# A change to a kernel

A Trainium2 kernel in Tile for eight cores. Each change is traced through the code before it is run; then its result is given, and at the end why.

## The inputs

From the reference program:

~~~python
D_MODEL = 1024
BATCH = 1
SEQ = 1024
DEPTH = 1
N_MIXERS = 2
N_META = 16
FOX_HEADS = 16
FOX_HEAD_DIM = D_MODEL // FOX_HEADS
FOX_Q_BLOCK = 128
HGRN_EXPAND = 128
HGRN_HEADS = D_MODEL // HGRN_EXPAND
HGRN_DK = HGRN_EXPAND
HGRN_DV = D_MODEL // HGRN_HEADS
HGRN_CHUNK = 64
FFN_HIDDEN = -(-8 * D_MODEL // (3 * 256)) * 256
N_FOX = (DEPTH + N_MIXERS - 1) // N_MIXERS
N_HGRN = DEPTH // N_MIXERS
EPS = 1e-6
kernel_name = "fox_hgrn2_interleaved_meta_trunk"
_drawn_inputs = setup_float32
def setup_float32(seed: int = 0) -> dict:
    key = jax.random.key(0)
    ks = jax.random.split(key, 18)
    D = D_MODEL
    nrm = lambda k, shape, fan: jax.random.normal(k, shape, jnp.float32) * fan ** -0.5
    gain = lambda k, shape: 1.0 + 0.02 * jax.random.normal(k, shape, jnp.float32)
    return {
        "x": jax.random.normal(ks[0], (BATCH, SEQ, D), jnp.float32),
        "meta_tokens": jax.random.normal(ks[1], (N_META, D), jnp.float32),
        "attn_norm": gain(ks[2], (DEPTH, D)),
        "ffn_norm": gain(ks[3], (DEPTH, D)),
        "final_norm": gain(ks[4], (D,)),
        "fox_w_in": nrm(ks[5], (N_FOX, D, 4 * D + FOX_HEADS), D),
        "fox_b_f": jax.random.uniform(ks[6], (N_FOX, FOX_HEADS), jnp.float32, 1.0, 4.0),
        "fox_q_norm": gain(ks[7], (N_FOX, FOX_HEAD_DIM)),
        "fox_k_norm": gain(ks[8], (N_FOX, FOX_HEAD_DIM)),
        "fox_w_out": nrm(ks[9], (N_FOX, D, D), D),
        "hgrn_w_in": nrm(ks[10], (N_HGRN, D, 4 * D), D),
        "hgrn_lower_bounds": 0.1 * jax.random.normal(ks[11], (DEPTH, D), jnp.float32),
        "hgrn_g_norm": gain(ks[12], (N_HGRN, HGRN_DV)),
        "hgrn_w_out": nrm(ks[13], (N_HGRN, D, D), D),
        "ffn_w_in": nrm(ks[14], (DEPTH, D, 2 * FFN_HIDDEN), D),
        "ffn_w_out": nrm(ks[15], (DEPTH, FFN_HIDDEN, D), FFN_HIDDEN),
    }
def setup_float32(seed=0):
    import zlib
    import numpy as np
    out = dict(_drawn_inputs(seed))
    spreads = {}
    factors = {'meta_tokens': 3.561,
     'attn_norm': 8.0,
     'ffn_norm': 4.117,
     'final_norm': 2.873,
     'fox_q_norm': 8.0,
     'fox_k_norm': 8.0}
    for name, (base, spread) in spreads.items():
        noise = np.random.default_rng([zlib.crc32(name.encode()), seed]).standard_normal(out[name].shape)
        drawn = base * np.exp(spread * noise) if base else spread * noise
        out[name] = __import__('jax').numpy.asarray(drawn.astype(out[name].dtype))
    for name, factor in factors.items():
        out[name] = (out[name] * factor).astype(out[name].dtype)
    return out
def setup_inputs():
    return {k: jnp.asarray(v).astype(jnp.bfloat16) for k, v in setup_float32(0).items()}
~~~

## The kernel

This version passes the check below. Lines that stand in the diff are not repeated here, as marked.

~~~python
import concourse.bass as bass
import concourse.tile as tile
from concourse import mybir
from concourse.kernels.custom_comms.operand import DstId, remote_transfer
from concourse.libnrt import PhysicalAddress, get_dma_mask_from_physical, logical_to_physical_core_id
BF, F16, F32 = mybir.dt.bfloat16, mybir.dt.float16, mybir.dt.float32
ACT = mybir.ActivationFunctionType
ALU = mybir.AluOpType
AX = mybir.AxisListType
D = 1024
KT = 8
NT = 8
HID = 2816
HB = 22
# ... lines 15 to 20 stand in the diff
    nc = tc.nc
    pid = nc.sync.partition_id()
    x = ins["x"][0]
    meta = ins["meta_tokens"]
    w_in = ins["fox_w_in"][0]
    out = outs[0][0]
    cpool = tc.sbuf_pool(name="const", bufs=1)
    work = tc.sbuf_pool(name="work", bufs=2)
    pp = tc.psum_pool(name="psum", bufs=1)
# ... lines 30 to 62 stand in the diff
        wfi, wfo, wo = {}, [], []
        def load_wfi(b):
            if b < 20:
                for a, o in enumerate((0, HID)):
                    t = cp.tile([128, KT, 512], BF, name="w8", tag="w8", bufs=16)
                    nc.sync.dma_start(out=t[:], in_=wfi_src[:, :, o + b * 128:o + b * 128 + 512])
                    for j in range(4):
                        wfi[a, b + j] = (t, j * 128)
                return
            t = cp.tile([128, KT, 512], BF, name="w8", tag="w8", bufs=16)
            for a, o in enumerate((0, HID)):
                nc.sync.dma_start(out=t[:, :, a * 256:(a + 1) * 256], in_=wfi_src[:, :, o + 20 * 128:o + 22 * 128])
                for j in range(2):
                    wfi[a, 20 + j] = (t, a * 256 + j * 128)
        def load_rows(src, lst, b, e):
# ... lines 78 to 87 stand in the diff
        xown = cp.tile([128, D], BF, name="xown")
        nc.sync.dma_start(out=xown[:], in_=x[bass.ds(pid * 128, 128), :])
        gffn = cp.tile([128, D], BF, name="gffn")
        nc.sync.dma_start(out=gffn[:], in_=ins["ffn_norm"][0:1, :].broadcast_to([128, D]))
        for b in range(4, HB, 4):
            load_wfi(b)
        gfin = cp.tile([128, D], BF, name="gfin")
# ... lines 95 to 105 stand in the diff
        nc.gpsimd.memset(neg_f[:], -1.0 / CS)
        upper = cp.tile([128, 128], F32, name="upper")
        nc.gpsimd.affine_select(out=upper[:], in_=neg_f[:], pattern=[[1, 128]], compare_op=ALU.is_ge,
                                fill=0.0, base=0, channel_multiplier=-1)
        zero_f = cp.tile([128, 128], F32, name="zero_f")
        nc.gpsimd.memset(zero_f[:], 0.0)
# ... lines 112 to 127 stand in the diff
        logf = cp.tile([128, 2, 9], F32, name="logf")
        pre = cp.tile([128, 2, 10], F32, name="pre")
        nc.vector.memset(pre[:, :, 0], 0.0)
        cneg = cp.tile([128, 2, 9], F32, name="cneg")
        vaug = cp.tile([128, 9, 130], BF, name="vaug")
        nc.vector.memset(vaug[:, :, 64:65], 1.0)
        qk = cp.tile([128, 9, 4, 72], F16, name="qk")
        nc.gpsimd.memset(qk[:, :, 0:2, 64:66], 0.0)
        nc.gpsimd.memset(qk[:, :, 0:2, 66:69], CS)
        nc.gpsimd.memset(qk[:, :, 2:4, 64:66], CS)
        kgain = cp.tile([128, 1], F32, name="kgain")
        nc.gpsimd.memset(kgain[:], 1.0)
        wg = cp.tile([128, KT, 514], F16, name="wg", tag="wg_hy")
        def gains(dst):
# ... lines 142 to 217 stand in the diff
            la = wk.tile([128, 2, 5], F32, name="la", tag="la", bufs=2)
            nc.scalar.activation(out=la[:, :, 0:n], in_=z, func=ACT.Abs)
            nc.scalar.activation(out=la[:, :, 0:n], in_=la[:, :, 0:n], func=ACT.Exp, scale=-1.0)
            nc.scalar.activation(out=la[:, :, 0:n], in_=la[:, :, 0:n], func=ACT.Ln, bias=1.0)
            nc.vector.scalar_tensor_tensor(out=logf[:, :, lo:i + 1], in0=z, scalar=0.0, in1=la[:, :, 0:n], op0=ALU.min, op1=ALU.subtract)
            for h in range(2):
                nc.vector.tensor_tensor_scan(out=pre[:, h, lo + 1:i + 2], data0=ones_f[:, 0:n], data1=logf[:, h, lo:i + 1],
                                             initial=pre[:, h, lo:lo + 1], op0=ALU.mult, op1=ALU.add)
        def a_cumsum(lo, i):
            pc = bank()
            pcv = pc[:, 0:18].rearrange("p (h a) -> p h a", h=2)[:, :, lo:i + 1]
            nc.tensor.matmul(pcv, lhsT=upper[:], rhs=logf[:, :, lo:i + 1], start=True, stop=False)
            nc.tensor.matmul(pcv, lhsT=neg_f[:], rhs=pre[:, :, lo:i + 1], start=False, stop=True)
            kc = [qk[:, lo:i + 1, 2:4, 66 + lv].rearrange("p a h -> p h a") for lv in range(3)]
            cn = cneg[:, :, lo:i + 1]
            nc.vector.tensor_copy(kc[0], pcv)
            nc.vector.tensor_tensor(out=kc[1], in0=pcv, in1=kc[0], op=ALU.subtract)
            nc.vector.tensor_tensor(out=cn, in0=pcv, in1=kc[0], op=ALU.subtract)
            nc.vector.tensor_tensor(out=kc[2], in0=cn, in1=kc[1], op=ALU.subtract)
        def a_kTm():
            nc.vector.scalar_tensor_tensor(out=kgain[0:64, :], in0=gqk[:, 0:1], scalar=0.125, in1=gqk[:, 1:2], op0=ALU.mult, op1=ALU.mult)
            pt = bank(F16)
            for h in range(2):
                nc.tensor.transpose(pt[0:NA, h * 16:(h + 1) * 16], qk[0:16, 0, 2 + h, 0:NA], ident[0:16, 0:16])
            nc.vector.tensor_scalar(out=kTm[0:NA].rearrange("p h t -> p (h t)"), in0=pt[0:NA, 0:32], scalar1=kgain[0:NA, :], scalar2=None, op0=ALU.mult)
        def a_qT(g, h):
# ... lines 244 to 260 stand in the diff
                i = t0 + j
                nc.tensor.matmul(pm[:, j * 16:(j + 1) * 16], lhsT=qT[h][:, i * 128:(i + 1) * 128], rhs=kTm[:, h, :], start=True, stop=True)
            nc.vector.reduce_max(mx[:, 0:nt, 0], pm[:, 0:nt * 16].rearrange("p (j k) -> p j k", k=16), axis=AX.X)
            yield
            for j in range(nt):
                i = t0 + j
                n = (i + 1) * 128
                lq = qT[h][:, i * 128:(i + 1) * 128]
                for a in range(0, n, 512):
                    e = min(n, a + 512)
                    b = bank()
                    nc.tensor.matmul(b[:, 0:e - a], lhsT=lq, rhs=kT[h][:, a:e], start=True, stop=e != n)
                    if e == n:
                        nc.tensor.matmul(b[:, e - a - 128:e - a], lhsT=identb[:], rhs=mqk[:], start=False, stop=True)
                    nc.vector.reduce_max(mx[:, j, 1 + a // 512:2 + a // 512], b[:, 0:e - a], axis=AX.X)
                    yield
            m = wk.tile([128, 4], F32, name="m", tag="m", bufs=2)
            nc.vector.reduce_max(m[:, 0:nt], mx[:, 0:nt, 0:2 + t0 // 4], axis=AX.X)
            nm = wk.tile([128, 4, 2], F16, name="nm", tag="nm", bufs=2)
            nc.vector.tensor_scalar(out=nm[:, 0:nt, 0], in0=m[:, 0:nt], scalar1=-1.0 / CS, scalar2=None, op0=ALU.mult)
            nc.vector.scalar_tensor_tensor(out=nm[:, 0:nt, 1], in0=m[:, 0:nt], scalar=-1.0 / CS, in1=nm[:, 0:nt, 0], op0=ALU.mult, op1=ALU.subtract)
            yield
# ... lines 283 to 289 stand in the diff
            po = bank(F32, "po", 2)
            pov = po[:].rearrange("p (i n) -> p i n", n=128)
            qc = qT[h][:, t0 * 128:t0 * 128 + W]
            n_left = [nt + t0 * nt + nt * (nt + 1) // 2]
            def pv(parts):
                for (j, w, q0, off) in parts:
                    kp = w.shape[0]
                    for i4 in range(q0 // 128, nt):
                        n_left[0] -= 1
                        nc.tensor.matmul(pov[:, i4, 0:65], lhsT=w[:, off + i4 * 128 - q0:off + i4 * 128 - q0 + 128],
                                         rhs=vaug[0:kp, j, v0:v0 + 65], start=(j == 0 and i4 == 0), stop=(n_left[0] == 0))
            b = bank()
            nc.tensor.matmul(b[0:16, 0:W], lhsT=kTm[:, h, :], rhs=qc, start=True, stop=True)
            pTm = wk.tile([16, 512], BF, name="pTm", tag="pTm", bufs=2)
            nc.scalar.activation(out=pTm[:, 0:W], in_=b[0:16, 0:W], func=ACT.Exp)
            todo = [[(0, pTm, 0, 0)]]
            yield
            per = 512 // W
            groups = [tuple(range(j, j + per)) for j in range(0, t0, per)]
            groups += [(t0,), (t0 + 1, t0 + 3), (t0 + 2,)] if nt == 4 else [(t0, t0 + 1)]
            for grp in groups:
                b = bank()
                off, parts = 0, []
                pT = wk.tile([128, 512], BF, name="pT", tag="pT", bufs=6)
# ... lines 314 to 326 stand in the diff
                yield
            for t in todo:
                pv(t)
                yield
            assert n_left[0] == 0
            dcol, d0 = (64, 0) if h == 0 else (0, 1)
            rd = wk.tile([128, 4], F32, name="rd", tag="rd", bufs=2)
            nc.vector.reciprocal(rd[:, 0:nt], pov[:, 0:nt, dcol])
            for i4 in range(nt):
                i = t0 + i4
                nc.vector.scalar_tensor_tensor(out=obuf[:, i, 64 * h:64 * h + 64], in0=pov[:, i4, d0:d0 + 64], scalar=rd[:, i4:i4 + 1],
                                               in1=sig[:, i, 64 * h:64 * h + 64], op0=ALU.mult, op1=ALU.mult)
            yield
        def o_transpose(c):
# ... lines 341 to 416 stand in the diff
            inc = cc.remote_dma_broadcast_einops(orow[:], oT[:].rearrange("p (s t) -> p s t", s=8), remote_sem=recv, rearrange="R p S t -> S p R t")
            cc.wait_inc(recv, inc, acquire=[orow[:]])
        hy = cp.tile([128, 2, 2, 512], F32, name="hy", tag="wg_hy")
        h1, y = hy[:, 0], hy[:, 1]
        hg = cp.tile([128, 2, 512], BF, name="hg", tag="qT0")
        hfT = cp.tile([128, KT, 128], F16, name="hfT", tag="qT1")
        ss2 = cp.tile([128, 4], F32, name="ss2")
        rr = cp.tile([128, 4], F32, name="rr")
        def square(src, k):
            jk = wk.tile([128, 512], BF, name="jk2", tag="jk2", bufs=1)
            nc.scalar.activation(out=jk[:, 0:src.shape[1]], in_=src, func=ACT.Square, accum_out=ss2[:, k:k + 1])
        def fold(k, init):
            nc.vector.tensor_scalar(out=rr[:, k:k + 1], in0=ss2[:, k:k + 1], scalar1=1.0 / D, scalar2=init, op0=ALU.mult, op1=ALU.add)
        def root(k):
            nc.scalar.activation(out=rr[:, k:k + 1], in_=rr[:, k:k + 1], func=ACT.Sqrt)
            nc.vector.reciprocal(rr[:, k:k + 1], rr[:, k:k + 1])
        with tc.manual_schedule(engines={mybir.EngineType.PE, mybir.EngineType.DVE, mybir.EngineType.Activation}):
            busy(16)
            for a in range(2):
                b = bank()
                for kt in range(KT):
                    nc.tensor.matmul(b[:], lhsT=orow[:, kt, :], rhs=wo[kt][0][:, wo[kt][1], a * 512:(a + 1) * 512], start=(kt == 0), stop=(kt == KT - 1))
                nc.vector.tensor_tensor(out=h1[:, a, :], in0=b[:], in1=xown[:, a * 512:(a + 1) * 512], op=ALU.add)
                square(h1[:, a, :], a)
                if a == 0:
                    nc.scalar.preload_act_table(ACT.Sqrt)
                    fold(0, EPS)
                nc.vector.tensor_tensor(out=hg[:, a, :], in0=h1[:, a, :], in1=gffn[:, a * 512:(a + 1) * 512], op=ALU.mult)
            busy(20)
            fold(1, rr[:, 0:1])
            root(1)
            diag = wk.tile([128, 128], F16, name="diag", tag="diag", bufs=1)
            nc.vector.tensor_scalar(out=diag[:], in0=ident[:], scalar1=rr[:, 1:2], scalar2=None, op0=ALU.mult)
            for a in range(2):
                b = bank()
                for j in range(4):
                    nc.tensor.matmul(b[:, j * 128:(j + 1) * 128], lhsT=hg[:, a, j * 128:(j + 1) * 128], rhs=diag[:], start=True, stop=True)
                bv = b[:].rearrange("p (k t) -> p k t", t=128)
                if a:
                    nc.scalar.copy(hfT[:, 4:8, :], bv)
                else:
                    nc.vector.tensor_copy(hfT[:, 0:4, :], bv)
            busy(4)
            act = cp.tile([128, HB, 128], BF, name="act", tag="wraw_act")
            for b0 in range(0, HB, 4):
                n = min(4, HB - b0)
                b = (bank(), bank())
                for j in range(n):
                    for a, o in enumerate((0, HID)):
                        wt, w0 = wfi[a, b0 + j]
                        for kt in range(KT):
                            nc.tensor.matmul(b[a][:, j * 128:(j + 1) * 128], lhsT=wt[:, kt, w0:w0 + 128], rhs=hfT[:, kt, :], start=(kt == 0), stop=(kt == KT - 1))
                sg = wk.tile([128, 512], F32, name="sg", tag="sg", bufs=2)
                nc.scalar.activation(out=sg[:, 0:n * 128], in_=b[0][:, 0:n * 128], func=ACT.Silu)
                nc.vector.tensor_tensor(out=act[:, b0:b0 + n, :], in0=b[1][:, 0:n * 128].rearrange("p (j t) -> p j t", t=128),
                                        in1=sg[:, 0:n * 128].rearrange("p (j t) -> p j t", t=128), op=ALU.mult)
            nc.scalar.preload_act_table(ACT.Sqrt)
            yv, hv = y.rearrange("p a n -> p (a n)"), h1.rearrange("p a n -> p (a n)")
            yo = cp.tile([128, 1024], BF, name="yo", tag="kT0")
            cols = ((0, 512), (512, 896), (896, 1024))
            for k, (n0, n1) in enumerate(cols):
                b = bank()
                for k_ in range(HB):
                    nc.tensor.matmul(b[:, 0:n1 - n0], lhsT=act[:, k_, :], rhs=wfo[k_][0][:, wfo[k_][1], n0:n1], start=(k_ == 0), stop=(k_ == HB - 1))
                nc.vector.tensor_tensor(out=yv[:, n0:n1], in0=b[:, 0:n1 - n0], in1=hv[:, n0:n1], op=ALU.add)
                square(yv[:, n0:n1], k)
                nc.vector.tensor_tensor(out=hv[:, n0:n1], in0=yv[:, n0:n1], in1=gfin[:, n0:n1], op=ALU.mult)
                fold(k, rr[:, k - 1:k] if k else EPS)
            root(2)
            for q in (2, 3):
                nc.vector.tensor_scalar(out=yo[:, q * 256:q * 256 + 256], in0=hv[:, q * 256:q * 256 + 256], scalar1=rr[:, 2:3], scalar2=None, op0=ALU.mult)
                q -= 2
                nc.scalar.activation(out=yo[:, q * 256:q * 256 + 256], in_=hv[:, q * 256:q * 256 + 256], func=ACT.Copy, scale=rr[:, 2:3])
        every = [cp.tile([128, 8, 512], BF, name="w8", tag="w8", bufs=16) for _ in range(2)]
        part = [every[q // 2][:, :, (q % 2) * 256:(q % 2) * 256 + 256] for q in range(4)]
        order = (2, 0, 3, 1)
        with tc.collective(replica_groups=[list(range(8))], shared_outs=[e[:] for e in every], sems=4) as cc:
            for arm in tc.SwitchCoreId([mybir.EngineType.Pool], n=256):
                rank = arm.logical % 8
                phys = [logical_to_physical_core_id(arm.logical - rank + r, arm.node_id_4, trn_type="TRN2") for r in range(8)]
                pa = PhysicalAddress.from_phys(phys[0], node_id=arm.node_id_4)
                mask = [get_dma_mask_from_physical(p, phys[0]) for p in phys]
                for q in order:
                    cc.remote_dma_fused([remote_transfer(
                        dst_ids=[DstId(rid=pa.rid, pnc=pa.pnc)], dma_engine_mask=mask[rank], remote_sem=cc.sems[q].sem,
                        src=yo[:, q * 256:q * 256 + 256], dst=part[q][:, rank, :])])
                if rank == 0:
                    for q in order:
                        cc.wait_inc(cc.sems[q], sum(m.bit_count() for m in mask), acquire=[part[q]])
        with tc.If(pid == 0):
            for q in order:
                nc.sync.dma_start(out=out.rearrange("(r p) f -> p r f", p=128)[:, :, q * 256:q * 256 + 256], in_=part[q])
~~~

## The check

Each version is built for the chip and then run in the instruction-level simulator with its race detector on. The run must end, and the outputs must be finite and agree with the reference within bounds. A version can fail by a data race, a semaphore race, a deadlock, NaN or inf, wrong values, a read of memory that it has not written, or a refusal by the build. The simulator fills memory that was never written with NaN and refuses most reads of bytes that still belong to an earlier tile. Tile gives a tile its slot at its first write; tiles of one tag take their slots in the order in which the code first writes them, while other ready work may be reordered; a deadlock over slots is found when the kernel is built.

## Change 1, to the kernel above

~~~diff
--- before.py
+++ after.py
@@ -15,6 +15,19 @@
 EPS = 1e-6
 NA = 69
 CS = 16.0
+ORDER = """
+S2 Z0 S0 Z1 G W1a R0 S1 R2 Z2 Z3 W1b W1c W1d Z4 S4 Z5 S3 Z6 R1 Q2 W2a W2b Z7 R3 W2c W2d N2 R4 Q1 Q4 Q3 V3 S5 V1 N1 Q0 N4
+S7 S6 V4 R5 N3 V2 N0 R7 R6 L0 Q7 q01 S8 V6 C0 R8 g0 Q5 N7 M Q6 Q8 K01 V5 N6 V7 N8 N5 V8 b_0 b_1 b_2 b_3 L1 q10 b_4 K00
+q00 q11 c_0 b_5 C1 a_0 a_1 a_2 b_6 a_3 K10 a_4 e_0 B_0 B_1 c_1 B_2 a_5 K11 c_2 c_3 B_3 c_4 a_6 c_5 c_6 B_4 B_5 A_0 g1
+c_7 c_8 d_0 c_9 A_1 e_1 e_2 A_2 B_6 e_3 c_10 A_3 e_4 C_0 d_1 C_1 A_4 C_2 C_3 d_2 A_5 C_4 e_5 C_5 d_3 C_6 d_4 e_6 A_6 C_7
+E_0 E_1 d_5 C_8 E_2 E_3 d_6 C_9 E_4 D_0 C_10 D_1 E_5 D_2 D_3 O0 E_6 E_7 D_4 D_5 D_6 O1
+"""
+ENGINES = """
+S0=ACT S1=DVE V1=ACT S2=DVE V2=DVE S3=ACT V3=ACT S4=DVE V4=DVE S5=DVE V5=DVE S6=ACT V6=ACT S7=ACT V7=DVE S8=ACT V8=ACT
+w1_0=ACT w1_1=ACT w1_2=DVE w1_3=ACT w1_4=POOL w1_5=DVE w1_6=ACT w1_7=DVE w2_0=ACT w2_1=ACT w2_2=ACT w2_3=POOL w2_4=DVE
+w2_5=DVE w2_6=DVE w2_7=DVE K00=ACT q00=ACT K01=ACT q01=DVE K10=ACT q10=ACT K11=ACT q11=ACT ma=ACT mb=ACT mc=ACT md=DVE
+me=ACT O0=DVE O1=DVE V0=DVE
+"""
 def input_shard_spec():
     return {}
 def kernel(tc, ins, outs):
@@ -30,33 +43,34 @@
     with cpool as cp, work as wk, pp as ps:
         def bank(dt=F32, tag="bk", bufs=6):
             return ps.tile([128, 512 if dt == F32 else 1024], dt, name=tag, tag=tag, bufs=bufs)
-        xg = [cp.tile([128, 4, D], BF, name="w8", tag="w8", bufs=16) for _ in range(2)]
-        xt = [xg[i // 4][:, i % 4, :] for i in range(NT)]
-        def load_x(eng, i, n):
-            eng.dma_start(out=xg[i // 4][:, i % 4:i % 4 + n, :],
-                          in_=x[i * 128:(i + n) * 128, :].rearrange("(j p) d -> p j d", p=128))
-        load_x(nc.scalar, 0, 2)
+        hT = [cp.tile([128, KT, 512], BF, name="w8", tag="w8", bufs=16) for _ in range(2)]
+        hTm = cp.tile([128, KT, 16], BF, name="hTm")
+        def load_xT(eng, t):
+            eng.dma_start_transpose(out=hT[t // 2][:, :, (t % 2) * 256:(t % 2) * 256 + 256], in_=x[t * 256:(t + 1) * 256, :])
+        load_xT(nc.scalar, 0)
+        nc.scalar.dma_start_transpose(out=hTm[:], in_=meta[:, :])
         g12 = cp.tile([8, 128], BF, name="g12")
         nc.scalar.dma_start(out=g12[:], in_=ins["attn_norm"][0].rearrange("(kt p) -> kt p", p=128))
-        xm = cp.tile([16, D], BF, name="xm")
-        nc.scalar.dma_start(out=xm[:], in_=meta[:, :])
-        gqk = cp.tile([64, 2], BF, name="gqk")
-        nc.gpsimd.dma_start(out=gqk[:, 0:1], in_=ins["fox_q_norm"][0].rearrange("(p o) -> p o", o=1))
-        nc.gpsimd.dma_start(out=gqk[:, 1:2], in_=ins["fox_k_norm"][0].rearrange("(p o) -> p o", o=1))
         nc.scalar.preload_act_table_set("natural_log_exp_and_others")
         wraw = cp.tile([128, KT, 514], BF, name="wraw", tag="wraw_act")
         w_src = w_in[:, 0:4 * D].rearrange("(kt p) (s c) -> p kt s c", p=128, s=4)
-        for s in range(4):
-            nc.sync.dma_start(out=wraw[:, :, s * 128:(s + 1) * 128],
-                              in_=w_src[:, :, s, bass.ds(pid * 128, 128)])
-        load_x(nc.sync, 2, 2)
+        def load_w(s, c0):
+            nc.sync.dma_start(out=wraw[:, :, c0:c0 + 128], in_=w_src[:, :, s, bass.ds(pid * 128, 128)])
+        load_w(0, 0)
+        load_w(1, 128)
+        load_xT(nc.sync, 1)
+        load_w(2, 256)
         nc.sync.dma_start(
-            out=wraw[:, :, 512:514],
+            out=wraw[:, :, 384:386],
             in_=w_in[:, bass.ds(pid * 2 + 4 * D, 2)].rearrange("(kt p) n -> p kt n", p=128))
+        load_w(3, 386)
         bfb = cp.tile([128, 2], BF, name="bfb")
         nc.sync.dma_start(out=bfb[:], in_=ins["fox_b_f"][0:1, bass.ds(pid * 2, 2)].broadcast_to([128, 2]))
-        load_x(nc.sync, 4, 2)
-        load_x(nc.sync, 6, 2)
+        load_xT(nc.sync, 2)
+        load_xT(nc.sync, 3)
+        gqk = cp.tile([64, 2], BF, name="gqk")
+        nc.sync.dma_start(out=gqk[:, 0:1], in_=ins["fox_q_norm"][0].rearrange("(p o) -> p o", o=1))
+        nc.sync.dma_start(out=gqk[:, 1:2], in_=ins["fox_k_norm"][0].rearrange("(p o) -> p o", o=1))
         wfi_src = ins["ffn_w_in"][0].rearrange("(kt p) n -> p kt n", p=128)
         wfo_src = ins["ffn_w_out"][0].rearrange("(b p) n -> p b n", p=128)
         wo_src = ins["fox_w_out"][0].rearrange("(kt p) n -> p kt n", p=128)
@@ -78,10 +92,6 @@
             t = cp.tile([128, 4, D], BF, name="w8", tag="w8", bufs=16)
             nc.sync.dma_start(out=t[:, 0:e - b, :], in_=src[:, b:e, :])
             lst.extend((t, j) for j in range(e - b))
-        hT = [cp.tile([128, 4, D], BF, name="w8", tag="w8", bufs=16) for _ in range(2)]
-        for t in hT:
-            nc.vector.memset(t[:, 0, 0:1], 0.0)
-        hTm = cp.tile([128, KT, 16], BF, name="hTm")
         load_wfi(0)
         load_rows(wo_src, wo, 0, 4)
         load_rows(wo_src, wo, 4, 8)
@@ -95,11 +105,15 @@
         nc.sync.dma_start(out=gfin[:], in_=ins["final_norm"].rearrange("(o n) -> o n", o=1).broadcast_to([128, D]))
         for b in range(0, HB, 4):
             load_rows(wfo_src, wfo, b, min(HB, b + 4))
+        zz = cp.tile([128, 256], BF, name="zz")
+        nc.vector.memset(zz[:], 0.0)
         ones_f = cp.tile([128, 128], F32, name="ones_f")
         nc.gpsimd.memset(ones_f[:], 1.0)
+        ones_b = cp.tile([128, 1], BF, name="ones_b")
+        nc.gpsimd.memset(ones_b[:], 1.0)
         ident = cp.tile([128, 128], F16, name="ident")
         identb = cp.tile([128, 128], BF, name="identb")
-        for t in (ident, identb):
+        for t in (identb, ident):
             nc.gpsimd.affine_select(out=t[:], in_=ones_f[:], pattern=[[-1, 128]], compare_op=ALU.is_equal,
                                     fill=0.0, base=0, channel_multiplier=1)
         neg_f = cp.tile([128, 128], F32, name="neg_f")
@@ -112,16 +126,8 @@
         mqk = cp.tile([128, 128], BF, name="mqk")
         nc.gpsimd.affine_select(out=mqk[:], in_=zero_f[:], pattern=[[-1, 128]], compare_op=ALU.is_ge,
                                 fill=-1e30, base=0, channel_multiplier=1)
-        mkq = cp.tile([128, 128], BF, name="mkq")
-        nc.gpsimd.affine_select(out=mkq[:], in_=zero_f[:], pattern=[[1, 128]], compare_op=ALU.is_ge,
-                                fill=-1e30, base=0, channel_multiplier=-1)
         expo = cp.tile([128, 4], F32, name="expo")
         nc.gpsimd.memset(expo[:], -0.5)
-        def rstd(out_ap, ss_ap, n, cols):
-            p = ss_ap.shape[0]
-            tmp = wk.tile([128, 4], F32, name="rs_tmp", tag="rs_tmp", bufs=4)
-            nc.gpsimd.tensor_scalar(out=tmp[0:p, 0:cols], in0=ss_ap, scalar1=1.0 / n, scalar2=EPS, op0=ALU.mult, op1=ALU.add)
-            nc.gpsimd.tensor_tensor(out=out_ap, in0=tmp[0:p, 0:cols], in1=expo[0:p, 0:cols], op=ALU.pow)
         g1 = cp.tile([128, KT], F32, name="g1")
         fbuf = cp.tile([128, 2, 9], F32, name="fbuf")
         nc.vector.memset(fbuf[:, :, 0], 1e4)
@@ -142,76 +148,98 @@
             pt = bank(BF)
             nc.tensor.transpose(pt[:, 0:8], g12[:], identb[0:8, 0:8])
             nc.vector.tensor_copy(dst[:], pt[:, 0:8])
-        def scale_w(c0, c1):
-            for kt in range(KT):
-                nc.vector.tensor_scalar(out=wg[:, kt, c0:c1], in0=wraw[:, kt, c0:c1], scalar1=g1[:, kt:kt + 1], scalar2=None, op0=ALU.mult)
+        on = dict(t.split("=") for t in ENGINES.split())
+        def scaled(which, out, in_, scale):
+            if on[which] == "ACT":
+                nc.scalar.activation(out=out, in_=in_, func=ACT.Copy, scale=scale)
+            else:
+                eng = nc.vector if on[which] == "DVE" else nc.gpsimd
+                eng.tensor_scalar(out=out, in0=in_, scalar1=scale, scalar2=None, op0=ALU.mult)
+        def copied(which, out, in_):
+            if on[which] == "ACT":
+                nc.scalar.copy(out, in_)
+            else:
+                nc.vector.tensor_copy(out, in_)
+        def scale_w(w, z):
+            c0, c1 = ((0, 256), (256, 514))[w - 1]
+            for kt in (2 * z, 2 * z + 1):
+                scaled(f"w{w}_{kt}", wg[:, kt, c0:c1], wraw[:, kt, c0:c1], g1[:, kt:kt + 1])
         qT = [cp.tile([128, 1024], F16, name=f"qT{h}", tag=f"qT{h}") for h in range(2)]
         kT = [cp.tile([128, 1024], F16, name=f"kT{h}", tag=f"kT{h}") for h in range(2)]
         kTm = cp.tile([128, 2, 16], F16, name="kTm")
         for t in (kTm, kT[0], qT[0], kT[1], qT[1]):
-            nc.gpsimd.memset(t[64:128], 0.0)
+            nc.vector.memset(t[64:128], 0.0)
         sig = cp.tile([128, 8, 128], F32, name="sig")
         obuf = cp.tile([128, 8, 128], BF, name="obuf")
         oT = cp.tile([128, 1024], BF, name="oT")
         st_ = {}
-        def busy(n):
+        def busy(n, src=None):
+            src = zz if src is None else src
             b = bank()
             for _ in range(n):
-                nc.tensor.matmul(b[:, 0:256], lhsT=identb[:], rhs=hT[0][:, 0, 0:256], start=True, stop=True)
-        def tile_of(i):
-            return (xm, 16) if i == 0 else (xt[i - 1], 128)
+                nc.tensor.matmul(b[:, 0:256], lhsT=zz[:, 0:128], rhs=src[:, 0:256], start=True, stop=True)
+        def rows(i):
+            return 16 if i == 0 else 128
         def xT(i, kt, n=1):
             if i == 0:
-                return hTm[:, kt:kt + n, :]
-            return hT[kt // 4][:, kt % 4:kt % 4 + n, (i - 1) * 128:i * 128]
+                return hTm[:, kt, :] if n == 1 else hTm[:, kt:kt + n, :]
+            t0 = (i - 1) % 4 * 128
+            h = hT[(i - 1) // 4]
+            return h[:, kt, t0:t0 + 128] if n == 1 else h[:, kt:kt + n, t0:t0 + 128]
+        def a_square(i):
+            sx = wk.tile([128, KT, 128], BF, name="sx", tag="sx", bufs=4)
+            o, a = sx[:, :, 0:rows(i)], xT(i, 0, KT)
+            if on[f"S{i}"] == "ACT":
+                nc.scalar.activation(out=o, in_=a, func=ACT.Square)
+            else:
+                eng = nc.vector if on[f"S{i}"] == "DVE" else nc.gpsimd
+                eng.tensor_tensor(out=o, in0=a, in1=a, op=ALU.mult)
+            st_["x", i] = sx
         def a_stat(i):
-            xx, p = tile_of(i)
-            junk = wk.tile([128, D], BF, name="junk", tag="junk", bufs=1)
-            ss = wk.tile([128, 1], F32, name="ss", tag="ss", bufs=4)
-            nc.scalar.activation(out=junk[0:p, :], in_=xx[0:p, :], func=ACT.Square, accum_out=ss[0:p, :])
-            r = wk.tile([128, 3], F32, name="r", tag="r", bufs=6)
-            rstd(r[0:p, 0:1], ss[0:p, :], D, 1)
-            nc.gpsimd.tensor_scalar(out=r[0:p, 1:2], in0=ss[0:p, :], scalar1=EPS / D, scalar2=EPS * EPS, op0=ALU.mult, op1=ALU.add)
-            nc.gpsimd.tensor_scalar(out=r[0:p, 2:3], in0=r[0:p, 0:1], scalar1=-1.0, scalar2=None, op0=ALU.mult)
+            p, sx = rows(i), st_["x", i]
+            b = bank()
+            for kt in range(KT):
+                nc.tensor.matmul(b[0:p, 0:1], lhsT=sx[:, kt, 0:p], rhs=ones_b[:], start=(kt == 0), stop=(kt == KT - 1))
+            r = wk.tile([128, 4], F32, name="r", tag="r", bufs=9)
+            nc.vector.tensor_scalar(out=r[0:p, 3:4], in0=b[0:p, 0:1], scalar1=1.0 / D, scalar2=EPS, op0=ALU.mult, op1=ALU.add)
+            nc.gpsimd.tensor_tensor(out=r[0:p, 0:1], in0=r[0:p, 3:4], in1=expo[0:p, 0:1], op=ALU.pow)
+            nc.gpsimd.tensor_scalar(out=r[0:p, 1:2], in0=r[0:p, 3:4], scalar1=EPS, scalar2=None, op0=ALU.mult)
+            if i:
+                nc.gpsimd.tensor_scalar(out=r[0:p, 2:3], in0=r[0:p, 0:1], scalar1=-1.0, scalar2=None, op0=ALU.mult)
             st_["r", i] = r
-        def a_transpose(i):
-            xx, p = tile_of(i)
-            bv = bank(BF, "po", 2)[:].rearrange("p (k t) -> p k t", t=128)
-            for kt in range(KT):
-                nc.tensor.transpose(bv[:, kt, 0:p], xx[0:p, kt * 128:(kt + 1) * 128], identb[0:p, 0:p])
-            nc.vector.tensor_copy(xT(i, 0, 4), bv[:, 0:4, 0:p])
-            nc.scalar.copy(xT(i, 4, 4), bv[:, 4:8, 0:p])
+        def values(i, v, f):
+            p, r = rows(i), st_["r", i]
+            scaled(f"V{i}" if i else "V0", vaug[0:p, i, :].rearrange("p (h d) -> p h d", d=65)[:, :, 0:64],
+                   v.rearrange("p (h d) -> p h d", d=64), r[0:p, 0:1])
+            nc.vector.scalar_tensor_tensor(out=fbuf[0:p, :, i], in0=f, scalar=r[0:p, 0:1], in1=bfb[0:p, :], op0=ALU.mult, op1=ALU.add)
         def a_projqk(i):
-            p = tile_of(i)[1]
-            r = st_["r", i]
+            p, r = rows(i), st_["r", i]
+            c0, nc_, nh = (0, 256, 4) if i else (128, 258, 2)
             pj = bank()
             for kt in range(KT):
-                nc.tensor.matmul(pj[0:p, 0:256], lhsT=xT(i, kt), rhs=wg[:, kt, 0:256], start=(kt == 0), stop=(kt == KT - 1))
-            pj4 = pj[0:p, 0:256].rearrange("p (a d) -> p a d", d=64)
+                nc.tensor.matmul(pj[0:p, 0:nc_], lhsT=xT(i, kt), rhs=wg[:, kt, c0:c0 + nc_], start=(kt == 0), stop=(kt == KT - 1))
+            pj4 = pj[0:p, 0:nh * 64].rearrange("p (a d) -> p a d", d=64)
             sq = wk.tile([128, 4, 64], F32, name="sq", tag="sq", bufs=2)
-            nc.scalar.activation(out=sq[0:p], in_=pj4, func=ACT.Square)
+            nc.scalar.activation(out=sq[0:p, 0:nh], in_=pj4, func=ACT.Square)
+            if i == 0:
+                values(0, pj[0:p, 128:256], pj[0:p, 256:258])
             s4 = wk.tile([128, 4], F32, name="s4", tag="s4", bufs=3)
-            nc.vector.reduce_sum(s4[0:p, :], sq[0:p], axis=AX.X)
-            r4 = wk.tile([128, 4], F32, name="r4", tag="r4", bufs=3)
+            nc.vector.reduce_sum(s4[0:p, 0:nh], sq[0:p, 0:nh], axis=AX.X)
+            r4 = wk.tile([128, 4], F32, name="r4", tag="r4", bufs=9)
             tmp = wk.tile([128, 4], F32, name="rs_tmp", tag="rs_tmp", bufs=4)
-            nc.gpsimd.tensor_scalar(out=tmp[0:p, :], in0=s4[0:p, :], scalar1=1.0 / 64, scalar2=r[0:p, 1:2], op0=ALU.mult, op1=ALU.add)
-            nc.gpsimd.tensor_tensor(out=r4[0:p, :], in0=tmp[0:p, :], in1=expo[0:p, :], op=ALU.pow)
+            nc.gpsimd.tensor_scalar(out=tmp[0:p, 0:nh], in0=s4[0:p, 0:nh], scalar1=1.0 / 64, scalar2=r[0:p, 1:2], op0=ALU.mult, op1=ALU.add)
+            nc.gpsimd.tensor_tensor(out=r4[0:p, 0:nh], in0=tmp[0:p, 0:nh], in1=expo[0:p, 0:nh], op=ALU.pow)
             st_["p", i] = (pj4, r4)
         def a_projv(i):
-            p = tile_of(i)[1]
-            r = st_["r", i]
             pj = bank()
             for kt in range(KT):
-                nc.tensor.matmul(pj[0:p, 0:258], lhsT=xT(i, kt), rhs=wg[:, kt, 256:514], start=(kt == 0), stop=(kt == KT - 1))
-            nc.vector.tensor_scalar(out=vaug[0:p, i, :].rearrange("p (h d) -> p h d", d=65)[:, :, 0:64],
-                                    in0=pj[0:p, 0:128].rearrange("p (h d) -> p h d", d=64), scalar1=r[0:p, 0:1], scalar2=None, op0=ALU.mult)
-            nc.vector.scalar_tensor_tensor(out=fbuf[0:p, :, i], in0=pj[0:p, 256:258], scalar=r[0:p, 0:1], in1=bfb[0:p, :], op0=ALU.mult, op1=ALU.add)
-            if i:
-                nc.scalar.activation(out=sig[:, i - 1, :], in_=pj[0:p, 128:256], func=ACT.Exp, scale=r[0:p, 2:3])
+                nc.tensor.matmul(pj[:, 0:258], lhsT=xT(i, kt), rhs=wg[:, kt, 256:514], start=(kt == 0), stop=(kt == KT - 1))
+            values(i, pj[:, 0:128], pj[:, 128:130])
+            nc.scalar.activation(out=sig[:, i - 1, :], in_=pj[:, 130:258], func=ACT.Exp, scale=st_["r", i][:, 2:3])
         def a_norm(i):
-            p = tile_of(i)[1]
+            p, nh = rows(i), 4 if i else 2
             pj4, r4 = st_["p", i]
-            nc.vector.tensor_tensor(out=qk[0:p, i, :, 0:64], in0=pj4, in1=r4[0:p, :].unsqueeze(2).broadcast_to([p, 4, 64]), op=ALU.mult)
+            nc.vector.tensor_tensor(out=qk[0:p, i, 4 - nh:4, 0:64], in0=pj4, in1=r4[0:p, 0:nh].unsqueeze(2).broadcast_to([p, nh, 64]), op=ALU.mult)
         def a_logf(lo, i):
             n = i + 1 - lo
             z = fbuf[:, :, lo:i + 1]
@@ -244,17 +272,17 @@
             pt = bank(F16)
             for j in range(4):
                 nc.tensor.transpose(pt[0:NA, j * 128:(j + 1) * 128], qk[:, 1 + 4 * g + j, h, 0:NA], ident[:])
-            nc.scalar.copy(qT[h][0:NA, g * 512:g * 512 + 512], pt[0:NA, 0:512])
+            copied(f"q{g}{h}", qT[h][0:NA, g * 512:g * 512 + 512], pt[0:NA, 0:512])
         def a_kT(g, h):
             pt = bank(F16)
             for j in range(4):
                 nc.tensor.transpose(pt[0:NA, j * 128:(j + 1) * 128], qk[:, 1 + 4 * g + j, 2 + h, 0:NA], ident[:])
-            nc.vector.tensor_scalar(out=kT[h][0:NA, g * 512:g * 512 + 512], in0=pt[0:NA, 0:512], scalar1=kgain[0:NA, :], scalar2=None, op0=ALU.mult)
+            scaled(f"K{g}{h}", kT[h][0:NA, g * 512:g * 512 + 512], pt[0:NA, 0:512], kgain[0:NA, :])
         def gate(g):
             s = sig[:, 4 * g:4 * g + 4, :]
             nc.scalar.activation(out=s, in_=s, func=ACT.Ln, bias=1.0)
             nc.scalar.activation(out=s, in_=s, func=ACT.Exp, scale=-1.0)
-        def p1(h, t0, nt):
+        def p1(u, h, t0, nt):
             mx = wk.tile([128, 4, 3], F32, name="mx", tag="mx", bufs=2)
             pm = bank()
             for j in range(nt):
@@ -283,7 +311,7 @@
             pt = bank(F16)
             for j in range(nt):
                 nc.tensor.transpose(pt[64:66, j * 128:(j + 1) * 128], nm[:, j, :], ident[:])
-            nc.vector.tensor_copy(qT[h][64:66, t0 * 128:(t0 + nt) * 128], pt[64:66, 0:nt * 128])
+            copied("m" + u, qT[h][64:66, t0 * 128:(t0 + nt) * 128], pt[64:66, 0:nt * 128])
             yield
         def p2(h, t0, nt):
             v0, W = 64 * h, nt * 128
@@ -314,13 +342,14 @@
                 for j in grp:
                     q0 = max(0, 128 * (j - t0))
                     n = W - q0
-                    diag_ = j >= t0
-                    nc.tensor.matmul(b[:, off:off + n], lhsT=kT[h][:, j * 128:(j + 1) * 128], rhs=qc[:, q0:W], start=True, stop=not diag_)
-                    if diag_:
-                        nc.tensor.matmul(b[:, off:off + 128], lhsT=identb[:], rhs=mkq[:], start=False, stop=True)
+                    nc.tensor.matmul(b[:, off:off + n], lhsT=kT[h][:, j * 128:(j + 1) * 128], rhs=qc[:, q0:W], start=True, stop=True)
                     parts.append((j + 1, pT, q0, off))
                     off += n
                 nc.scalar.activation(out=pT[:, 0:off], in_=b[:, 0:off], func=ACT.Exp)
+                for (j, _, _, o) in parts:
+                    if j > t0:
+                        nc.gpsimd.affine_select(out=pT[:, o:o + 128], in_=pT[:, o:o + 128], pattern=[[1, 128]], compare_op=ALU.is_ge,
+                                                fill=0.0, base=0, channel_multiplier=-1)
                 todo.append(parts)
                 if len(todo) > 2:
                     pv(todo.pop(0))
@@ -341,76 +370,31 @@
             pt = bank(BF)
             for i4 in range(4):
                 nc.tensor.transpose(pt[:, i4 * 128:(i4 + 1) * 128], obuf[:, 4 * c + i4, :], identb[:])
-            nc.vector.tensor_copy(oT[:, c * 512:(c + 1) * 512], pt[:, 0:512])
-        def piece(g):
-            return lambda: next(g)
-        def emit(*steps):
-            for st in steps:
-                if isinstance(st, tuple):
-                    g, n = st
-                    if n:
-                        for _ in range(n):
-                            next(g)
-                    else:
-                        for _ in g:
-                            pass
+            copied(f"O{c}", oT[:, c * 512:(c + 1) * 512], pt[:, 0:512])
+        units = dict(a=(0, 0, 4), b=(1, 0, 4), c=(0, 4, 4), d=(1, 4, 2), e=(1, 6, 2))
+        gens = {u: p1(u, *v) for u, v in units.items()}
+        gens.update((u.upper(), p2(*v)) for u, v in units.items())
+        spans = ((0, 4), (5, 8))
+        steps = dict(G=lambda: gains(g1), M=a_kTm)
+        for i in range(9):
+            steps.update({f"S{i}": lambda i=i: a_square(i), f"R{i}": lambda i=i: a_stat(i), f"Q{i}": lambda i=i: a_projqk(i),
+                          f"N{i}": lambda i=i: a_norm(i), f"V{i}": lambda i=i: a_projv(i)})
+        for w in (1, 2):
+            for z in range(4):
+                steps[f"W{w}{'abcd'[z]}"] = lambda w=w, z=z: scale_w(w, z)
+        for g in range(2):
+            steps.update({f"L{g}": lambda g=g: a_logf(*spans[g]), f"C{g}": lambda g=g: a_cumsum(*spans[g]),
+                          f"g{g}": lambda g=g: gate(g), f"O{g}": lambda g=g: o_transpose(g)})
+            for h in range(2):
+                steps.update({f"K{g}{h}": lambda g=g, h=h: a_kT(g, h), f"q{g}{h}": lambda g=g, h=h: a_qT(g, h)})
+        with tc.manual_schedule(engines={mybir.EngineType.PE, mybir.EngineType.DVE, mybir.EngineType.Activation, mybir.EngineType.Pool}):
+            for name in ORDER.split():
+                if name[0] == "Z":
+                    busy(3)
+                elif name[1:2] == "_":
+                    next(gens[name[0]])
                 else:
-                    st()
-        def mix(g, f, ng=0):
-            k = 0
-            while ng == 0 or k < ng:
-                if next(f, StopIteration) is StopIteration:
-                    return
-                if next(g, StopIteration) is StopIteration:
-                    return
-                k += 1
-        with tc.manual_schedule(engines={mybir.EngineType.PE, mybir.EngineType.DVE, mybir.EngineType.Activation, mybir.EngineType.Pool}):
-            gains(g1)
-            a_transpose(1)
-            a_stat(1)
-            a_transpose(2)
-            a_stat(2)
-            a_transpose(0)
-            a_stat(0)
-            scale_w(0, 256)
-            a_projqk(0)
-            a_projqk(1)
-            scale_w(256, 514)
-            a_transpose(3)
-            a_stat(3)
-            for i in range(9):
-                if 1 <= i and i + 3 < 9:
-                    a_transpose(i + 3)
-                if i >= 2:
-                    a_projqk(i)
-                if i == 6:
-                    a_cumsum(0, 4)
-                a_projv(i)
-                if i >= 1:
-                    a_norm(i - 1)
-                if i == 4:
-                    a_logf(0, 4)
-                if 1 <= i and i + 3 < 9:
-                    a_stat(i + 3)
-                if i == 7:
-                    a_kTm()
-                    a_kT(0, 0)
-                    a_qT(0, 0)
-            a0, b0, c0, d0, d2 = p1(0, 0, 4), p1(1, 0, 4), p1(0, 4, 4), p1(1, 4, 2), p1(1, 6, 2)
-            A0, B0, C0, D0, D2 = p2(0, 0, 4), p2(1, 0, 4), p2(0, 4, 4), p2(1, 4, 2), p2(1, 6, 2)
-            emit((a0, 2), lambda: a_logf(5, 8), (a0, 1), lambda: a_kT(0, 1), lambda: a_qT(0, 1), lambda: a_norm(8), (a0, 3),
-                 lambda: a_cumsum(5, 8), (b0, 2), (a0, 0), (b0, 1), lambda: a_qT(1, 0), (b0, 1), lambda: gate(0),
-                 (A0, 2), (b0, 2), (A0, 1), lambda: a_kT(1, 0), (b0, 0), (A0, 1), lambda: a_kT(1, 1), lambda: a_qT(1, 1))
-            emit((c0, 2), (A0, 0))
-            mix(B0, c0, 6)
-            emit(lambda: gate(1), (c0, 1), (d0, 2), (c0, 0))
-            emit((B0, 0))
-            mix(C0, d0, 3)
-            emit((d2, 1), (d0, 0), lambda: o_transpose(0))
-            mix(C0, d2, 4)
-            emit((D0, 2), (d2, 0), (D0, 2), (C0, 0), (D0, 0))
-            emit((D2, 0))
-            o_transpose(1)
+                    steps[name]()
         orow = cp.tile([128, 8, 128], BF, name="orow")
         with tc.collective(replica_groups=[list(range(8))], shared_outs=[orow[:]], sems=1) as cc:
             (recv,) = cc.sems
~~~

### Trace

1. The diff, hunk by hunk.
 - ORDER and ENGINES tables are added.
 - x and meta arrive by DMA transpose into `hT` (tag `w8`, 16 slots) and `hTm`; `xg` and `xm` go; `wraw` columns become q, k, v, f, gate; `gqk` moves to the sync queue.
 - The old `hT` tiles and their memsets go.
 - `zz` and `ones_b` are added; `mkq` and `rstd` go.
 - New: `scaled`, `copied`, `a_square` (tag `sx`, 4), and `a_stat` through a `bk` bank; `r` and `r4` get 9 slots. `busy` reads `zz`.
 - `a_qT`, `a_kT`, `p1` and `o_transpose` choose their engine by table.
 - `p2` masks after Exp with a Pool `affine_select` on `pT`.
 - The emission code becomes a walk over ORDER, inside `manual_schedule` for PE, DVE, Activation and Pool.

2. Transposes. `load_xT(nc.scalar, 0)` fills `hT[0]` columns 0:256, tokens 0 to 255, which are tiles 1 and 2. The remaining calls fill 256:512 and both halves of `hT[1]`. `hTm` is [128, 8, 16] from meta [16, 1024]; a 16-element bf16 row is 32 bytes. Are streams on two queues a hazard? The Trainium skill's DMA page says two transposing streams in flight corrupt each other unless the later waits for full completion; Tile serializes transposing streams. No printed line defeats that.

3. Columns. Tile 0 multiplies `wg` 128:386: k at 0:128, v at 128:256, f at 256:258, as `values(0, pj[0:p, 128:256], pj[0:p, 256:258])` reads. Tiles 1 to 8 multiply 256:514: v 0:128, f 128:130, gate 130:258, matching `a_projv`. The loads at 384:386 and 386:514 agree.

4. Statistics. `r[0:p, 3:4]` is mean plus EPS. Column 0 is its power -0.5, and column 1 is EPS times it, equal to the old ss·EPS/D + EPS². `ones_b` is memset before use. Column 2 is skipped for tile 0, and only `a_projv` with i ≥ 1 reads it. Closed.

5. First-phase order. R2, R1, R4, R3, R0, R7, R5, R6 and R8 each precede their Q. W1d precedes Q2, and W2d precedes Q0 and V3. V1 to V4 and Q0 precede L0; V5 to V8 precede L1; C0 and N0 precede M; M and C0 precede K01; C1 precedes K10. Tile 0's q columns are now unwritten, but `a_qT` starts at index 1 + 4g. Closed.

6. Banks. `pj` lives from Q to N. At most three are open together: Q1, Q4, Q3, and later Q5, Q6, Q8. Other `bk` tiles close within their own step. Six slots suffice. `sx` has at most three live, for example S5, S7, S6 before R5; four slots suffice.

7. Generator lengths. `p1` for a and b (nt = 4, t0 = 0) yields 1 + 4 + 1 + 1 = 7, so a_0 to a_6. For c each row tile has two blocks: 1 + 8 + 2 = 11. For d and e: 1 + 4 + 2 = 7. `p2` yields 7 for A and B, 11 for C, 7 for D and 8 for E. ORDER has these counts, so no `next` runs dry.

8. Accumulators. `po` has two slots. B and A are live together, then C with A: C's first `pv` write is at C_2, after B_6. E's first write at E_2 follows A_6. Although D_0 stands before C_10, D's first write is at D_2, after C_10. Tile gives a slot at first write, so this closes. `pT` keeps at most two tiles per unit between steps plus a new one, within six.

9. `p1`'s scratch tiles. Could the new interleaving hold more than two `mx` tiles? The unchanged line is `mx = wk.tile([128, 4, 3], F32, name="mx", tag="mx", bufs=2)`. Its first write is in step _0: `nc.vector.reduce_max(mx[:, 0:nt, 0], ...)`. Its last read is `nc.vector.reduce_max(m[:, 0:nt], mx[:, 0:nt, 0:2 + t0 // 4], axis=AX.X)`, which runs in the step after the block loop: _5 for a, b, d and e, and _9 for c.

10. The walk for that tag:
 - b_0 takes slot 0.
 - c_0 takes slot 1; b is still live.
 - b_5 is the last read of b's tile, so slot 0 becomes free.
 - a_0 takes slot 0. Live: c and a.
 - The order goes on `a_0 a_1 a_2 b_6 a_3 K10 a_4 e_0 B_0 B_1 c_1 B_2 a_5`.
 - e_0 writes a third `mx`. Slot 0 is held until a_5 and slot 1 until c_9, and both stand after e_0.

11. Can the order yield? Both the e_0 write and the a_5 and c_9 reads are VectorE instructions, and DVE is in `manual_schedule(engines={... DVE ...})`, so ORDER fixes their sequence. The e_0 `reduce_max` needs a release that only a later instruction of the same queue gives. The Trainium skill states that VectorE's queue is strict FIFO, so no later read can overtake. The old emission never did this: it took `(a0, 0)` to its end before c0 began, and `mix(B0, c0, 6)` and `(c0, 1), (d0, 2)` kept c and d as the only two. d2 began after C0's mixing with d0 had left c finished. The new order is what adds the third.

12. Is a_4 perhaps already the last reader? For a, nt = 4 and n = 128, 256, 384, 512, so `range(0, n, 512)` gives one block for each j. Step 0 is `pm`, steps 1 to 4 are the four blocks, and step 5 holds the read. So a_4 still writes `mx[:, 3, 1:2]`, and the tile is live at e_0. The cycle stands.

13. Remaining place: the mask after Exp. `mkq` no longer precedes Exp, so future keys enter it unmasked. With q and k gains near 8, scores have a spread near 64. The forget logits have spread near 8, so -c_k rises by roughly two per token. Exponents above 88 inside a diagonal block are expected, and `pT` would receive inf before `affine_select` replaces it with 0. The selected offsets are right: a part's first field is j + 1, so `j > t0` covers every diagonal block. This is a second concern, met only if the kernel runs.

14. Ranking. The `mx` cycle is certain on every schedule that keeps ORDER, and it is met when slots are allocated during the build. The inf before the mask could matter only in a run. The forecast is a deadlock over the two `mx` slots at e_0, with units c and a still holding both.

Verdict before the run: it deadlocks (chance of passing: 4 in 100).

### Result

The version deadlocked.

~~~text
concourse.bass_interp.DeadlockException: Deadlock detected!
Tile mx_820 (needed by I-824, InstTensorReduce from kernel.py::291) is waiting for a slot of tag 'mx' (without tag= or offset=, a tile's tag is its name) of pool 'work' (bufs=2); all of that tag's slots are held by mx_766, mx_785.
Tile w8_166 (needed by I-167, InstDMACopy from kernel.py::93) is waiting for a slot of tag 'w8' (without tag= or offset=, a tile's tag is its name) of pool 'const' (bufs=16); all of that tag's slots are held by w8_127, w8_129, w8_131, w8_133, w8_139, w8_141, w8_143, w8_145, w8_147, w8_149, w8_151, w8_153, w8_155, w8_160, w8_162, w8_164.
If the tiles on a line above must be live at the same time, raise bufs= for their tag or give some of them another tag.
Core 0, ins I-169, InstDMACopy from kernel.py::93 deadlocked waiting for instruction I-167, InstDMACopy from kernel.py::93 to start in instruction I-169
Core 0, ins I-171, InstDMACopy from kernel.py::93 deadlocked waiting for instruction I-169, InstDMACopy from kernel.py::93 to start in instruction I-171
Core 0, ins I-837, InstTensorReduce from kernel.py::303 deadlocked waiting for instruction I-824, InstTensorReduce from kernel.py::291 to start in instruction I-837
Core 0, ins I-850, InstTensorReduce from kernel.py::306 deadlocked waiting for instruction I-837, InstTensorReduce from kernel.py::303 to start in instruction I-850
Core 0, ins I-852, InstTensorScalarPtr from kernel.py::308 deadlocked waiting for instruction I-850, InstTensorReduce from kernel.py::306 to complete in instruction I-852
Core 0, ins I-853, InstTensorScalarPtr from kernel.py::309 deadlocked waiting for instruction I-850, InstTensorReduce from kernel.py::306 to complete in instruction I-853
Core 0, ins I-853, InstTensorScalarPtr from kernel.py::309 deadlocked waiting for instruction I-852, InstTensorScalarPtr from kernel.py::308 to complete in instruction I-853
[cut]
~~~

## Trying a fix

Steps 10 to 12 found this fault: mx_820, needed by I-824, is e's tile, and mx_766 and mx_785 are c's and a's. The `w8` lines likely follow from the stall, and the message is cut. ORDER needs a third `mx` slot; adding it keeps the interleaving.

~~~diff
--- before.py
+++ after.py
@@ -284,5 +284,5 @@
             nc.scalar.activation(out=s, in_=s, func=ACT.Exp, scale=-1.0)
         def p1(u, h, t0, nt):
-            mx = wk.tile([128, 4, 3], F32, name="mx", tag="mx", bufs=2)
+            mx = wk.tile([128, 4, 3], F32, name="mx", tag="mx", bufs=3)
             pm = bank()
             for j in range(nt):
~~~

Three slots hold c, a and e at e_0. At d_0 the live tiles are c and e, a having ended at a_5, so d takes the third. `m` and `nm` never have more than two live. The extra slot adds 48 bytes per partition before padding. The remaining risks are the unmasked Exp, whose inf the select should replace by fill, and numerical agreement of the transposed loads; both look smaller than even odds. Chance of passing: 82 in 100.

The patched version produced NaN or inf.

~~~text
concourse.bass_interp.WorkerFailure: Worker process crashed during simulation: 1 (exit code 1), 2 (exit code 1), 3 (exit code 1), 4 (exit code 1), 5 (exit code 1), 6 (exit code 1), 7 (exit code 1), 8 (exit code 1)
Worker 1 raised bass_rust.NonfiniteError: dt.float32@bk_830_set:[[512, 128], [1, 512]]_acted has 1400 nonfinite elements, 2.13623046875%
(The other workers' errors are in this exception's `raised`, and on stderr.)
~~~

### A second try, on top of the first

The slot deadlock is gone, and the second fault that step 13 described now shows. The message reports 1400 nonfinite elements, 2.136 percent of 512 by 128, in the activation result of bank bk_830. In `p2` change 1 made the score matmul `stop=True` without the `mkq` product, so `nc.scalar.activation(out=pT[:, 0:off], in_=b[:, 0:off], func=ACT.Exp)` meets future keys whose scores `nm` does not bound. The group `(t0,)` has n = 512, and its diagonal block holds 8128 future pairs, enough for 1400. The Pool `affine_select` comes after the nonfinite result exists. A repair can supply the mask before Exp. The bank accumulation with `mkq` does this in fp32, so those lines come back and the late select goes; `p1` already masks through `mqk`.

~~~diff
--- before.py
+++ after.py
@@ -127,4 +127,7 @@
         nc.gpsimd.affine_select(out=mqk[:], in_=zero_f[:], pattern=[[-1, 128]], compare_op=ALU.is_ge,
                                 fill=-1e30, base=0, channel_multiplier=1)
+        mkq = cp.tile([128, 128], BF, name="mkq")
+        nc.gpsimd.affine_select(out=mkq[:], in_=zero_f[:], pattern=[[1, 128]], compare_op=ALU.is_ge,
+                                fill=-1e30, base=0, channel_multiplier=-1)
         expo = cp.tile([128, 4], F32, name="expo")
         nc.gpsimd.memset(expo[:], -0.5)
@@ -343,12 +346,11 @@
                     q0 = max(0, 128 * (j - t0))
                     n = W - q0
-                    nc.tensor.matmul(b[:, off:off + n], lhsT=kT[h][:, j * 128:(j + 1) * 128], rhs=qc[:, q0:W], start=True, stop=True)
+                    diag_ = j >= t0
+                    nc.tensor.matmul(b[:, off:off + n], lhsT=kT[h][:, j * 128:(j + 1) * 128], rhs=qc[:, q0:W], start=True, stop=not diag_)
+                    if diag_:
+                        nc.tensor.matmul(b[:, off:off + 128], lhsT=identb[:], rhs=mkq[:], start=False, stop=True)
                     parts.append((j + 1, pT, q0, off))
                     off += n
                 nc.scalar.activation(out=pT[:, 0:off], in_=b[:, 0:off], func=ACT.Exp)
-                for (j, _, _, o) in parts:
-                    if j > t0:
-                        nc.gpsimd.affine_select(out=pT[:, o:o + 128], in_=pT[:, o:o + 128], pattern=[[1, 128]], compare_op=ALU.is_ge,
-                                                fill=0.0, base=0, channel_multiplier=-1)
                 todo.append(parts)
                 if len(todo) > 2:
~~~

Future keys receive -1e30 before Exp and come out as 0, while allowed keys stay bounded by the maximum that `p1` subtracts. The product adds no bank and no slot; `mkq` takes 256 bytes per partition. Both matmuls use the path that the passing kernel had. The remaining risk is a fault still hidden behind this one, in the transposed loads, the collective phase or the final comparison. Chance of passing: 86 in 100.

The patched version passed the check.

The run confirms that three `mx` slots and the mask before Exp together satisfy the check; the patched version was not run on a chip. For the check the patch cures both faults. It gives up the Pool mask after Exp, with its saving of one matmul for each diagonal block; ORDER and ENGINES stay. Moving `e_0` behind `a_5` would not do alone, since d_0 also stands before c_9.

## Why change 1 failed

A tile takes its slot at its first write, as the check states, and Tile gives the slot back only after all accesses to the tile. An order fixed by `manual_schedule` must therefore place a freeing read before the write that needs its slot when both are on the same engine, as here on DVE. Before the change the emission protected the two `mx` slots: it ran a and b to their ends before c began, and c to its end before d2 began.

The second fault has its own rule. The simulator refuses a nonfinite result when the activation writes it, so a later select is too late, even where it would replace every such value by 0. For this check the input of Exp has to be bounded. A mask added before Exp is one way to do that, and the `mkq` product did so before the change. The first patch already removes the slot cycle; the second patch answers this refusal. By the code, the select would have put 0 over every future key's value before `pv` read it, so the refusal does not show that the outputs would have been wrong. The `mqk` product in `p1` does not stand in for it: it keeps future keys out of the maximum only, and leaves their scores in `p2` unbounded.

On a chip. The build stops while the instructions are being ordered, so no program exists and nothing reaches a chip.

The trace in hindsight. The forecast was right. Step 10 decided it, with steps 11 and 12 closing the two ways out: DVE order cannot yield, and a_4 still writes `mx[:, 3, 1:2]`.

Step 11 is loose in one detail: `(c0, 0)` had already finished c before `mix(C0, d0, 3)` ran, and d2 then began with only d0 still holding an `mx` tile. The recount of step 7 agrees on 7 steps for a, b, d and e, on 11 for c, and on 7, 7, 11, 7 and 8 for A, B, C, D and E.

Step 2 rested on Tile's serializing of transposes, and no run tested that alone. Step 13's concern was real: once the deadlock was gone, the run stopped at nonfinite values from Exp. Step 14 ranked it rightly as the fault that needs a run to show.

To carry over. When a change reorders generator steps under a fixed engine order, walk each tag from first write to last read across all units in the new order and compare the most tiles live at once with `bufs`, even where the tile's own line is unchanged. When it moves a mask behind Exp, bound the masked inputs too: an intermediate inf can fail the check before the mask removes it.
